# A change to a kernel

A Trainium2 kernel in Tile. Each change is traced through the code before it is run; then its result is given, and at the end why.

## The inputs

From the reference program:

~~~python
D_MODEL = 2048
BATCH = 1
SEQ = 128
DEPTH = 1
DEC_BATCH = 1
DEC_SEQ = 512
PAST_LEN = 128
GRID_W = 64
MLA_HEADS = 8
QK_NOPE = 128
QK_ROPE = 64
V_HEAD = 128
Q_LORA = 512
KV_LORA = 256
MLA_WIDTH = MLA_HEADS * V_HEAD
ROPE_AXIS_FREQS = QK_ROPE // 4
ROPE_THETA = 10000.0
Q_BLOCK = 128
RWKV_HEADS = 16
RWKV_HEAD = 64
RWKV_WIDTH = RWKV_HEADS * RWKV_HEAD
DECAY_LORA = 64
ICLR_LORA = 64
GATE_LORA = 128
MIX_WIDTH = MLA_WIDTH + RWKV_WIDTH
OFF_KV = Q_LORA
OFF_KR = OFF_KV + KV_LORA
OFF_RW = OFF_KR + QK_ROPE
RW_COLS = 3 * RWKV_WIDTH + DECAY_LORA + ICLR_LORA + GATE_LORA
IN_COLS = OFF_RW + RW_COLS
D_FF = ((8 * D_MODEL + 3 * 256 - 1) // (3 * 256)) * 256
LN_EPS = 1e-5
RMS_EPS = 1e-6
GN_EPS = 64e-5
ALPHA = (2.0 * DEPTH) ** 0.25
BETA = (8.0 * DEPTH) ** -0.25
kernel_name = "hymba_mla_rwkv7_flow_step"
F32 = jnp.float32
~~~

The reference program's inputs, by name, type and shape:

~~~text
x_prompt: float32 [1, 128, 2048]
x_sample: float32 [1, 512, 2048]
cache_ckv: float32 [1, 1, 128, 256]
cache_krope: float32 [1, 1, 128, 64]
state_wkv_fwd: float32 [1, 1, 16, 64, 64]
state_wkv_bwd: float32 [1, 1, 16, 64, 64]
c: float32 [1, 2048]
c_ctx: float32 [2048]
w_mod: float32 [1, 2048, 12288]
b_mod: float32 [1, 12288]
w_in: float32 [1, 2048, 4160]
q_norm_g: float32 [1, 512]
kv_norm_g: float32 [1, 256]
w_uq: float32 [1, 512, 1536]
w_uk: float32 [1, 256, 1024]
w_uv: float32 [1, 256, 1024]
tok_shift_mu: float32 [1, 3328]
w0_fwd: float32 [1, 1024]
w_up_fwd: float32 [1, 64, 1024]
a0_fwd: float32 [1, 1024]
a_up_fwd: float32 [1, 64, 1024]
w0_bwd: float32 [1, 1024]
w_up_bwd: float32 [1, 64, 1024]
a0_bwd: float32 [1, 1024]
a_up_bwd: float32 [1, 64, 1024]
g_up: float32 [1, 128, 1024]
k_k: float32 [1, 1024]
k_a: float32 [1, 1024]
r_k: float32 [1, 1024]
gn_g: float32 [1, 1024]
gn_b: float32 [1, 1024]
w_out: float32 [1, 2048, 2048]
ln1_g: float32 [1, 2048]
ln1_b: float32 [1, 2048]
w_ffn_gate: float32 [1, 2048, 5632]
w_ffn_up: float32 [1, 2048, 5632]
w_ffn_down: float32 [1, 5632, 2048]
ln2_g: float32 [1, 2048]
ln2_b: float32 [1, 2048]
~~~

## The kernel

This version passes the check below. Parts that the changes do not touch are left out, as marked.

~~~python
import math
from contextlib import ExitStack
import concourse.bass as bass
import concourse.tile as tile
from concourse import mybir
from concourse._compat import with_exitstack
F32 = mybir.dt.float32
F32R = mybir.dt.float32r
AF = mybir.ActivationFunctionType
ALU = mybir.AluOpType
AX = mybir.AxisListType
PSUM = bass.MemoryType.PSUM
P = 128
NS = 512
NP = 128
NT = NS + NP
HN = NT // 2
NK = NT + NP
HK = NK // 2
D = 2048
KT = D // P
FF = 5632
NFF = FF // P
NPAIR = 8
C = 64
NCH = NT // C
NWIN = 33
ALPHA = 2.0 ** 0.25
LN_EPS = 1e-5
RMS_EPS = 1e-6
GN_EPS = 64e-5
EXPH = math.exp(-0.5)
VEC = {}
_off = 0
for _n, _w in (("bmod", 192), ("qg", 4), ("kvg", 2), ("mu", 26), ("w0", 16), ("a0", 16), ("kk", 8), ("ka", 8),
               ("rk", 8), ("gng", 8), ("gnb", 8), ("ln1g", 16), ("ln1b", 16), ("ln2g", 16), ("ln2b", 16)):
    VEC[_n] = (_off, _w)
    _off += _w
NV = _off
CST = {}
_off = 0
for _n, _w in (("ident", 128), ("gmask", 128), ("lmask", 32), ("par", 2), ("blk", 128), ("cen", 128), ("blk2", 2), ("sel", 2),
               ("ones", 1), ("rot", 128), ("rst", 320)):
    CST[_n] = (_off, _w)
    _off += _w
NC_ = _off
N_S = 12
N_E = 3
N_W = 6
HSC = 1.2
N_RAW = 4
N_WS = 2
N_PART = 6
W_HOP = 1.6
M_HOP = 5.0
N_A = 20
N_K = 9
N_F = 63
N_Q = 4
N_R = 10
NORM1 = "TG"
NORM2 = "GTGV"
class Tensor:
    def __init__(self, eng):
        self.eng, self.now = eng, 0.0
    def matmul(self, out, lhsT, rhs, start, stop):
        n = 1
        for s in rhs.shape[1:]:
            n *= s
        k, m = lhsT.shape[0], lhsT.shape[-1]
        if rhs.dtype == F32R and n >= 256:
            t = n
        else:
            t = 4 * max(n, 16) * (0.25 if m <= 32 and n > 64 else 0.7 if m <= 32 else 0.8 if m <= 64 else 1.0)
        self.now += t / 2400.0
        self.eng.matmul(out, lhsT, rhs, start=start, stop=stop)
    def transpose(self, out, x, ident):
        self.now += 0.11
        self.eng.transpose(out, x, ident)
class Job:
    def __init__(self, gen, rank):
        self.gen, self.rank, self.ready, self.done, self.result = gen, rank, 0.0, False, None
class Jobs:
    def __init__(self, pe):
        self.pe, self.live = pe, []
    def spawn(self, gen, rank):
        job = Job(gen, rank)
        job.ready = self.pe.now
        self.live.append(job)
        return job
    def step(self):
        free = [j for j in self.live if not isinstance(j.ready, Job) or j.ready.done]
        for j in free:
            if isinstance(j.ready, Job):
                j.ready = self.pe.now
        now = max(self.pe.now, min(j.ready for j in free))
        job = min((j for j in free if j.ready <= now), key=lambda j: j.rank)
        self.pe.now = now
        try:
            w = next(job.gen)
            job.ready = w if isinstance(w, Job) else self.pe.now + w
        except StopIteration as e:
            job.done, job.result = True, e.value
            self.live.remove(job)
    def run(self, until=None):
        while self.live and not (until and until.done):
            self.step()
@with_exitstack
def step_kernel(ctx: ExitStack, tc: tile.TileContext, a: dict, o: dict, upto: int = 99, npairs: int = NPAIR, dbg=None):
    nc = tc.nc
    V, A, G, DMA = nc.vector, nc.scalar, nc.gpsimd, nc.sync
    T = Tensor(nc.tensor)
    cp = ctx.enter_context(tc.tile_pool(name="cp", bufs=1))
    sctx = ExitStack()
    sp = sctx.enter_context(tc.tile_pool(name="sp", bufs=1))
    acc_ps = sctx.enter_context(tc.tile_pool(name="accps", bufs=2, space=PSUM))
    m_ps = sctx.enter_context(tc.tile_pool(name="mps", bufs=3, space=PSUM))
    dram = ctx.enter_context(tc.tile_pool(name="dram", bufs=1, space=bass.MemoryType.DRAM))
    uid = [0]
    def nm(s):
        uid[0] += 1
        return f"{s}_{uid[0]}"
    def tile_(name, n, tag, bufs, dtype=F32):
        return sp.tile([P, n], dtype, tag=tag, name=nm(name), bufs=bufs)
    rctx = ExitStack()
    rp = rctx.enter_context(tc.tile_pool(name="rp", bufs=1))
    def rtile(name, n, tag, bufs, dtype=F32):
        return rp.tile([P, n], dtype, tag=tag, name=nm(name), bufs=bufs)
    def slot(name, dtype=F32):
        return rtile(name, NT, "s", N_S, dtype)
    def edge(name):
        return tile_(name, 644, "e", N_E)
    def half(name):
        return rtile(name, HN, "h", 1)
    def half5(name):
        return rtile(name, 512, "h5", 4)
    def small(name, n=16):
        return tile_(name, n, "sm", 16)
    def acc():
        return acc_ps.tile([P, 2, 512], F32, tag="acc", name=nm("acc"))
    def mps():
        return m_ps.tile([P, 512], F32, tag="m", name=nm("m"))
    def xps():
        return m_ps.tile([P, 512], F32, tag="x", name=nm("x"), bufs=1)
    vec = cp.tile([P, NV], F32, name="vec")
    DMA.dma_start(out=vec, in_=a["vecs"])
    cst = sp.tile([P, NC_], F32, name="cst")
    DMA.dma_start(out=cst, in_=a["consts"])
    def vcol(name, i=0, n=1):
        return vec[:, VEC[name][0] + i: VEC[name][0] + i + n]
    def con(name):
        return cst[:, CST[name][0]: CST[name][0] + CST[name][1]]
    ident = con("ident")
    mhalf = cp.tile([P, 16], F32, name="mhalf")
    G.memset(mhalf, -0.5)
    def tt(eng, out, x, y, op):
        eng.tensor_tensor(out=out, in0=x, in1=y, op=op)
    def ts(eng, out, x, s1, s2=None, op0=ALU.mult, op1=ALU.add):
        if s2 is None:
            eng.tensor_scalar(out=out, in0=x, scalar1=s1, scalar2=None, op0=op0)
        else:
            eng.tensor_scalar(out=out, in0=x, scalar1=s1, scalar2=s2, op0=op0, op1=op1)
    def stt(out, x, s, y, op0, op1):
        V.scalar_tensor_tensor(out=out, in0=x, scalar=s, in1=y, op0=op0, op1=op1)
    def act(out, x, f, bias=0.0, scale=1.0):
        A.activation(out, x, f, bias=bias, scale=scale)
    def derived(name, src, n, s1, s2):
        t = cp.tile([P, n], F32, name=name)
        ts(V, t, src, s1, s2)
        return t
    mu_h = derived("mu_h", vcol("mu", 0, 26), 26, 0.5, 0.0)
    mu_c = derived("mu_c", vcol("mu", 0, 26), 26, -1.0, 1.0)
    w0_h = derived("w0_h", vcol("w0", 0, 16), 16, 0.5, 0.0)
    a0_h = derived("a0_h", vcol("a0", 0, 16), 16, 0.5, 0.0)
    ka_h = derived("ka_h", vcol("ka", 0, 8), 8, 0.5, 0.0)
    ka_c = derived("ka_c", vcol("ka", 0, 8), 8, -0.5, 1.0)
    def load_raw(src):
        raw = tile_("raw", 512, "raw", N_RAW)[:, :src.shape[-1]]
        DMA.dma_start(out=raw, in_=src)
        return raw
    def split_w(r):
        n = r.shape[-1]
        hi = tile_("whi", 512, "whi", N_WS, F32R)[:, :n]
        lo = tile_("wlo", 512, "wlo", N_WS, F32R)[:, :n]
        A.copy(hi, r)
        tt(V, lo, r, hi.bitcast(F32), ALU.subtract)
        return hi, lo
    def split_x(x, mk, n=NT):
        hi, lo = mk("xh", F32R), mk("xl", F32R)
        A.copy(hi[:, :n], x)
        tt(V, lo[:, :n], x, hi[:, :n].bitcast(F32), ALU.subtract)
        return hi, lo
    def mm3(ps, w, cols, x, first, last):
        (wh, wl), (xh, xl) = w, x
        for i, (ww, xx) in enumerate(((wh, xh), (wh, xl), (wl, xh))):
            for h in range(2):
                T.matmul(ps[:, h, :HN], ww[:, cols: cols + P], xx[:, h * HN: h * HN + HN],
                         start=first and i == 0, stop=last and i == 2)
            yield 0.0
    def granule(ps, w, g, xs):
        for k in range(4):
            kt = g * 4 + k
            yield from mm3(ps, w, k * P, xs[kt], kt == 0, kt == len(xs) - 1)
    class Weights:
        def __init__(self, srcs):
            self.srcs = iter(srcs)
            self.raw, self.ahead = None, None
            self.get()
            self.get()
        def get(self):
            w, self.ahead = self.ahead, None if self.raw is None else split_w(self.raw)
            src = next(self.srcs, None)
            self.raw = None if src is None else load_raw(src)
            return w
    def big(ps, ws, xs):
        for g in range(len(xs) // 4):
            yield from granule(ps, ws.get(), g, xs)
    def tiles(srcs, n, g0=0):
        return (src[g0 + g] for src in srcs for g in range(n))
    def run(gen):
        for _ in gen:
            pass
    def pv(ps):
        return ps[:, :, :HN]
    def sv(s):
        return s[:, :NT].rearrange("p (h n) -> p h n", h=2)
    mod = cp.tile([P, 96, 2], F32, name="mod")
    def wmod_pairs(n):
        for k in range(0, KT, 2):
            raw = rtile("wm", 2 * NT, "w", N_W)[:, :1024].rearrange("p (k c) -> p k c", k=2)
            DMA.dma_start(out=raw, in_=a["w_mod"][n, k: k + 2].rearrange("k p c -> p k c"))
            yield raw[:, 0]
            yield raw[:, 1]
    def wmod_ahead(n):
        raw = [load_raw(a["w_mod"][n, kt]) for kt in range(2)]
        for kt in range(KT):
            yield raw.pop(0)
            if kt + 2 < KT:
                raw.append(load_raw(a["w_mod"][n, kt + 2]))
    def wmod_chunk(n, raws=wmod_ahead):
        ps = xps()
        for kt, raw in enumerate(raws(n)):
# ... lines 243 to 261 left out
    def mcol(kind, kt, cond):
        return mod[:, kind * 16 + kt, cond: cond + 1]
    def modulate(x, h, mk, ks, kc, kt):
        ts(V, h[:, :NS], x[:, :NS], mcol(kc, kt, 0), mcol(ks, kt, 0))
        ts(V, h[:, NS:NT], x[:, NS:NT], mcol(kc, kt, 1), mcol(ks, kt, 1))
        return split_x(h[:, :NT], mk)
    hctx = ExitStack()
    hp = hctx.enter_context(tc.tile_pool(name="hp", bufs=1))
    ct = hp.tile([P, KT, 2], F32, name="ct")
    DMA.dma_start(out=ct, in_=a["cT"])
    cs = hp.tile([P, KT, 32], F32, name="cs")
    G.memset(cs, 0.0)
    ctt = hp.tile([P, KT, 2], F32, name="ctt")
# ... lines 275 to 277 left out
    def hslot(name, dtype=F32):
        return hp.tile([P, NT], dtype, tag="hs", name=nm(name), bufs=32)
    rkv_d = [[dram.tile([P, NT], F32, name=f"rkv{i}{j}") for j in range(3)] for i in range(npairs)]
    att_d = [dram.tile([P, NT], F32, name=f"att{j}") for j in range(7)]
    mix_d = [dram.tile([P, NT], F32, name=f"mix{j}") for j in range(16)]
    x2_d = [dram.tile([P, NT], F32, name=f"xx{j}") for j in range(16)]
    def long(name):
        return rtile(name, 2 * NT, "w", N_W)
# ... lines 286 to 299 left out
    xw, xa, xl = (rp.tile([P, NT], F32R, name=n) for n in ("xw", "xa", "xl"))
    sg_d = dram.tile([P, NT], F32, name="sg_d")
# ... lines 302 to 304 left out
    order = ExitStack()
    order.enter_context(tc.manual_schedule(engines={mybir.EngineType.PE}))
    def first_mods():
        for n in range(4):
            yield from wmod_chunk(n, wmod_pairs)
            yield from wmod_chunk(4 + n, wmod_pairs)
            for kt in range(4 * n, 4 * n + 4):
                x, h = slot("x"), edge("h")
                DMA.dma_start(out=x, in_=a["xT"][kt])
                h1.append(modulate(x, h, hslot, 0, 1, kt))
    done = {"pair": 0}
    def shifted(f, p0, p1, mk=edge):
        i, j = divmod(f - 2, 3)
        for cols, t in token_shift(p0, p1, f, mk):
            DMA.dma_start(out=rkv_d[i][j][:, cols], in_=t)
        done["pair"] = (f - 1) // 3
    def low_rank():
        for cols, t in token_shift(ps0[:, 0, :HN], ps0[:, 1, :HN], 0):
            act(t[0:64], t[0:64], AF.Tanh)
            t2 = long("tx")[:, cols]
            DMA.dma_start(out=t2[64:128], in_=t[0:64])
            DMA.dma_start(out=t2[0:64], in_=t[64:128])
            A.copy(xw[0:64, cols], t[0:64])
            A.copy(xw[64:128, cols], t2[64:128])
            A.copy(xa[0:64, cols], t2[0:64])
            A.copy(xa[64:128, cols], t[64:128])
            tt(V, xl[0:64, cols], t[0:64], xw[0:64, cols].bitcast(F32), ALU.subtract)
            tt(V, xl[64:128, cols], t[64:128], xa[64:128, cols].bitcast(F32), ALU.subtract)
    def gate_input():
        for cols, t in token_shift(ps1[:, 0, :HN], ps1[:, 1, :HN], 1):
            act(t, t, AF.Tanh, scale=0.5)
            ts(V, t, t, 0.5, 0.5)
            DMA.dma_start(out=sg_d[:, cols], in_=t)
# ... lines 338 to 383 left out
    def rows(h):
        return slice(64 * h, 64 * h + 64)
    def ch(t):
        return t.rearrange("p (c t) -> p c t", t=C)
    def cc(e):
        return slice(e * C, e * C + C)
    def hrow(h):
        return rows(1 - h)
    def wide(name):
        return rtile(name, 2 * NT, "w", N_W).rearrange("p (c b t) -> p c b t", b=2, t=C)
    def h10(t):
        return t.rearrange("p (c t) -> p c t", t=32)
    nd_bufs = [rp.tile([P, 512], F32, name=f"nd{i}") for i in range(1)]
    u_bufs = [rp.tile([P, NT], F32, name=f"uf{i}") for i in range(1)]
# ... lines 398 to 407 left out
        tb = rtile("it", 272, "it", 1)
# ... lines 409 to 442 left out
        def d32(lhs, rhs):
            ps = mps()
            for e, b in blocks:
                pr = slice(32 * b, 32 * b + 32)
                T.matmul(ps[pr, 32 * e: 32 * e + 32], lhs(pr, e, b), rhs[pr, e, :], start=True, stop=True)
            return h10(ps[:, :HN])
# ... lines 449 to 478 left out
    SPL = ((0, 384), (384, 256))
    def stat_cols(sq, rhs, n, bank=mps):
        ps = bank()
        for c in range(5):
            T.matmul(ps[:, c * n: c * n + n], sq[:, c * P: c * P + P], rhs, start=True, stop=True)
        return ps
    def spread(st, n, ps2=None):
        outs = []
        w_ = P // n
        for q, (c0, w) in enumerate(SPL):
            ps = mps() if ps2 is None else ps2[:, q, :]
            for j in range(w // P):
                c = c0 // P + j
                for e in range(n):
                    lhs = st[:, c * n + e: c * n + e + 1].broadcast_to([P, w_])
                    T.matmul(ps[w_ * e: w_ * e + w_, j * P: j * P + P], lhs, ident, start=True, stop=True)
            outs.append(ps)
        return outs
    def rpow(src, n, eps, scale, floor=False):
        st = small("st")
        if floor:
            ts(V, st[:, :n], src, eps, None, ALU.max)
        else:
            ts(V, st[:, :n], src, scale, eps)
        rt = small("rt")
        tt(G, rt[:, :n], st[:, :n], mhalf[:, :n], ALU.pow)
        return rt
    def nat(d, j):
        h = j if d == 0 else 1 - j
        return slice(h * HN, h * HN + HN)
    def view(t, d, j):
        v = t[:, nat(d, j)]
        return v if d == 0 else v[:, ::-1]
    def rwkv_load(i):
        sh = {"carry": rtile("cy", 2 * C, "cy", 1)}
        raw = load_raw(a["lora"][i])
# ... lines 515 to 533 left out
    HV = [slice(0, HN), slice(HN, NT)]
# ... lines 535 to 569 left out
    def rwkv_prep(i, j, sh, u):
        r, kk = sh["r"], sh["kk"]
        ld, ta, dd, nb = (u.pop(n) for n in ("ld", "ta", "dd", "nb"))
        nk = u["nk"] = wide("nk")
        pr = u["pr"] = [wide("pr") for _ in range(2)]
        dd5 = ch(dd)
        for h in range(2):
            rh = rows(h)
            stt(nk[rh, :, h, :], ch(nb)[rh], -0.5, ch(ld)[rh], ALU.mult, ALU.mult)
            tt(V, nk[rh, :, 1 - h, :], ch(ta)[rh], ch(ld)[rh], ALU.mult)
            for d in range(2):
                es = slice(5 * d, 5 * d + 5)
                kv_, rv_ = (ch(t[rh, nat(d, j)]) for t in (kk, r))
                if d == 1:
                    kv_, rv_ = kv_[:, ::-1, ::-1], rv_[:, ::-1, ::-1]
                tt(V, pr[h][rh, es, 0, 1:C], kv_[:, :, 1:C], dd5[rh, es, 0:C - 1], ALU.mult)
                A.copy(pr[h][rh, es, 0, 0:1], kv_[:, :, 0:1])
                tt(G, pr[h][rh, es, 1, :], rv_, dd5[rh, es, :], ALU.mult)
        vr = u["vr"] = half("vr")
        A.copy(vr, view(sh["v"], 1, j))
        yield HOP["vr"]
    def rwkv_grams(i, j, sh, u):
        nk, pr, v = u["nk"], u["pr"], sh["v"]
        sv_, zv, bk = u["sv"], u["zv"], u["bk"] = wide("sv"), wide("zv"), wide("bk")
        for d in range(2):
            src = v[:, nat(0, j)] if d == 0 else u["vr"]
            es = slice(5 * d, 5 * d + 5)
            ps = mps()
            for c in range(5):
                for h in range(2):
                    T.matmul(ps[hrow(h), cc(c)], src[rows(h), cc(c)], ident[rows(h), rows(h)], start=True, stop=True)
            for h in range(2):
                A.copy(sv_[hrow(h), es, h, :], ch(ps[hrow(h), :HN]))
                V.tensor_copy(zv[hrow(h), es, h, :], ch(ps[hrow(h), :HN]))
            yield 0.0
        yield HOP["nk"]
        for e0, n in EG:
            ps = mps()
            for e in range(n):
                T.transpose(ps[:, e * P: e * P + P], nk[:, e0 + e].rearrange("p b t -> p (b t)"), ident)
            A.copy(bk[:, e0: e0 + n].rearrange("p c b t -> p (c b t)"), ps[:, :n * P])
            yield 0.0
        yield HOP["pr"]
        mab, mrb = u["mab"], u["mrb"] = ch(slot("mab")), ch(slot("mrb"))
        for e0, n in EG:
            es = slice(e0, e0 + n)
            for h in range(2):
                ps = mps()
                for e in range(n):
                    T.matmul(ps[:, e * P: e * P + P], nk[rows(h), e0 + e].rearrange("p b t -> p (b t)"),
                             pr[h][rows(h), e0 + e].rearrange("p b t -> p (b t)"), start=True, stop=True)
                ps4 = ps[:, :n * P].rearrange("p (c b t) -> p c b t", b=2, t=C)
                q = 1 - h
                A.copy(mab[rows(h), es], ps4[rows(h), :, 0, :])
                tt(V, pr[h][rows(q), es].rearrange("p c b t -> p c (b t)"),
                   ps4[rows(q)].rearrange("p c b t -> p c (b t)"),
                   con("gmask")[rows(q)].unsqueeze(1).broadcast_to([C, n, P]), ALU.mult)
                tt(V, mrb[rows(h), es], ps4[rows(h), :, 1, :],
                   con("gmask")[rows(h), C:].unsqueeze(1).broadcast_to([C, n, C]), ALU.mult)
                yield HOP["gram"]
    EG = ((0, 4), (4, 4), (8, 2))
    AFTER = {(0, 0): ("next", "next", "next", "next", "carry"), (0, 1): ("next", "final", "next", "next", "carry"),
             (1, 0): ("next", "next", None, "next", "final"), (1, 1): ("next", "next", "next", "next", None)}
    def rwkv_chain(i, j, sh, u):
        sv_, zv, bk, mrb, pr, dc, cy = u["sv"], u["zv"], u["bk"], u["mrb"], u["pr"], u["dc"], sh["carry"]
        def lanes(t, h, e):
            return t[rows(h), e: e + 6: 5, h, :]
        def lane2(t, h):
            return t[rows(h), :2 * C].rearrange("p (d v) -> p d v", v=C)
        if j == 0:
            sh["fs"] = rtile("fs", 2 * C, "fs", 2)
            sh["y"] = slot("y")
        for h in range(2):
            if j == 0:
                for d, e in ((0, 0), (1, 7)):
                    DMA.dma_start(out=sv_[rows(h), e, h, :], in_=a["states"][d, i, rows(h)])
                G.memset(sv_[rows(h), 5, h, :], 0.0)
            else:
                G.tensor_copy(lanes(sv_, h, 0), lane2(cy, h))
                G.memset(sv_[rows(h), 3, h, :], 0.0)
        for e in range(5):
            px = mps()
            for d in range(2):
                for h in range(2):
                    T.matmul(px[rows(h), cc(d)], pr[h][:, 5 * d + e, 0, :], sv_[:, 5 * d + e, h, :], start=True, stop=True)
            xs = rtile("xs", 2 * C, "xs", 2)
            A.copy(xs, px[:, :2 * C])
            yield HOP["x"]
            psg = mps()
            for d in range(2):
                for h in range(2):
                    T.matmul(psg[rows(h), cc(d)], u["u"][rows(h), cc(5 * d + e)], xs[rows(h), cc(d)], start=True, stop=True)
            A.copy(lanes(zv, 0, e), lane2(psg, 0))
            V.tensor_copy(lanes(zv, 1, e), lane2(psg, 1))
            yield HOP["s"]
            to = [AFTER[j, d][e] for d in range(2)]
            ds = [d for d in range(2) if to[d]]
            pn = mps()
            for d in ds:
                for h in range(2):
                    T.matmul(pn[rows(h), cc(d)], bk[:, 5 * d + e, h, :], zv[:, 5 * d + e, h, :], start=True, stop=True)
            sd = rtile("sd", 2 * C, "xs", 2)
            n = len(ds)
            for h in range(2):
                rh = rows(h)
                es = slice(5 * ds[0] + e, 5 * ds[-1] + e + 1, 5)
                dv = slice(ds[0] * C, ds[-1] * C + C)
                s2 = sd[rh, dv].rearrange("p (d v) -> p d v", v=C)
                tt(V, s2, pn[rh, dv].rearrange("p (d v) -> p d v", v=C), sv_[rh, es, h, :], ALU.add)
                dcb = dc[rh, es].unsqueeze(2).broadcast_to([C, n, C])
                if len(set(to[d] for d in ds)) == 1:
                    dst = lanes(sv_, h, e + 1) if to[ds[0]] == "next" and n == 2 else \
                        sv_[rh, 5 * ds[0] + e + 1: 5 * ds[0] + e + 2, h, :] if to[ds[0]] == "next" else \
                        (cy if to[ds[0]] == "carry" else sh["fs"])[rh, dv].rearrange("p (d v) -> p d v", v=C)
                    tt(V, dst, s2, dcb, ALU.mult)
                else:
                    for q, d in enumerate(ds):
                        dst = sv_[rh, 5 * d + e + 1, h, :] if to[d] == "next" else sh["fs"][rh, cc(d)]
                        tt(V, dst, s2[:, q], dcb[:, q], ALU.mult)
            yield HOP["p"] if e < 4 else 0.0
        if j == 1:
            DMA.dma_start(out=o["states"][i], in_=sh["fs"])
        y = sh["y"]
        for d in range(2):
            ps = mps()
            for c in range(5):
                e = 5 * d + c
                oc, ms = (c, slice(0, C)) if d == 0 else (4 - c, slice(None, None, -1))
                for h in range(2):
                    T.matmul(ps[rows(h), cc(oc)], sv_[:, e, h, :], pr[h][:, e, 1, :][:, ms], start=True, stop=False)
                for h in range(2):
                    T.matmul(ps[rows(h), cc(oc)], zv[rows(h), e, h, :], mrb[rows(h), e, :][:, ms], start=False, stop=True)
            if j == 0:
                A.copy(y[:, nat(d, j)], ps[:, :HN])
            else:
                tt(V, y[:, nat(d, j)], ps[:, :HN], y[:, nat(d, j)], ALU.add)
            yield 0.0
    def rwkv_bonus(i, sh):
        r, v, ks = (sh[n] for n in ("r", "v", "ks"))
        stt(ks, ks, vcol("rk", i), r, ALU.mult, ALU.mult)
        yield HOP["p"]
        for hs in HV:
            ps = mps()
            T.matmul(ps[:, :HN], con("blk"), ks[:, hs], start=True, stop=True)
            tt(V, ks[:, hs], ps[:, :HN], v[:, hs], ALU.mult)
            yield HOP["bank"]
    def rwkv_post(i, sh):
        ks, y = sh["ks"], sh["y"]
        gw = rtile("gw", P, "gw", 1)
        DMA.dma_start(out=gw, in_=a["g_up"][i])
        ysq, sg = slot("ysq"), slot("sg")
        DMA.dma_start(out=sg, in_=sg_d)
        for hs in HV:
            ps = mps()
            T.matmul(ps[:, :HN], con("cen"), y[:, hs], start=True, stop=True)
            act(ysq[:, hs], ps[:, :HN], AF.Square)
            V.tensor_copy(y[:, hs], ps[:, :HN])
            yield HOP["bank"]
        yield HOP["x"]
        ss = stat_cols(ysq, con("blk2"), 2)
        rn = rpow(ss[:, :10], 10, GN_EPS, 1.0 / 64)
        yield HOP["pow"]
        for (c0, w), ps in zip(SPL, spread(rn, 2)):
            tt(V, y[:, c0: c0 + w], y[:, c0: c0 + w], ps[:, :w], ALU.mult)
        act(y, y, AF.Identity, bias=vcol("gnb", i), scale=vcol("gng", i))
        tt(G, y, y, ks, ALU.add)
        for hs in HV:
            ps = mps()
            T.matmul(ps[:, :HN], gw, sg[:, hs], start=True, stop=True)
            tt(V, y[:, hs], y[:, hs], ps[:, :HN], ALU.mult)
            yield HOP["bank"]
        DMA.dma_start(out=mix_d[8 + i], in_=y)
    def rwkv():
        def start(i):
            while done["pair"] <= i:
                yield 1.0
            sh = yield from rwkv_load(i)
            u = yield from rwkv_decays(i, 0, sh)
            return sh, u
        def beside_first(i, sh, last):
            if last:
                yield from rwkv_post(*last)
            return sh, (yield from rwkv_decays(i, 1, sh))
        def beside_second(i, sh):
            yield from rwkv_bonus(i, sh)
            if i + 1 < npairs:
                return (yield from start(i + 1))
        sh, u = yield from start(0)
        last = None
        for i in range(npairs):
            for j in range(2):
                yield from rwkv_prep(i, j, sh, u)
                yield from rwkv_grams(i, j, sh, u)
                side = jobs.spawn(beside_second(i, sh) if j else beside_first(i, sh, last), 1)
                u["u"] = yield from inverse(u["mab"])
                yield from rwkv_chain(i, j, sh, u)
                last = (i, sh)
                yield side
                if side.result:
                    sh, u = side.result
        yield from rwkv_post(*last)
    def wmods(first):
        yield first
        for n in range(8, 24):
            yield from wmod_chunk(n)
    HOP = {"load": 4.0, "pow": 3.2, "bank": 0.3, "vr": 1.0, "nk": 2.0, "pr": 2.0, "gram": 0.3, "inv": 12.0, "d32": 1.0,
           "d32b": 1.6, "d64": 1.2, "x": 0.4, "s": 0.5, "p": 0.9}
    HOP = {k: v * HSC for k, v in HOP.items()}
    mods = jobs.spawn(first_mods(), 2)
    if upto >= 2:
        jobs.spawn(rwkv(), 0)
    mg = jobs.spawn(main(), 4)
    if upto >= 3:
        wm = jobs.spawn(wmods(mods), 2)
    jobs.run(mg)
    if upto >= 3:
        jobs.run(wm)
    hctx.close()
    if upto < 3:
        jobs.run()
        order.close()
        if dbg and "rw" in dbg:
            t = edge("dbg")
            DMA.dma_start(out=t[:, :NT], in_=mix_d[8])
            DMA.dma_start(out=dbg["rw"], in_=t[:, :NT])
        rctx.close()
        return
    SCALE = 1.0 / math.sqrt(192.0)
    actx = ExitStack()
    wctx = ExitStack()
    ap_ = actx.enter_context(tc.tile_pool(name="ap", bufs=1, reuse_waits="tile"))
    def aslot(name, dtype=F32):
        return ap_.tile([P, NT], dtype, tag="as", name=nm(name), bufs=N_A)
    def kslot(name, dtype=F32):
        return ap_.tile([P, NK], dtype, tag="ak", name=nm(name), bufs=N_K)
    def rms(j0, n, gname, width, mk):
        raw = []
        ssum = aslot("ssum")
        for j in range(n):
            t = mk("araw")
            DMA.dma_start(out=t[:, :NT], in_=att_d[j0 + j])
            raw.append(t)
            if j == 0:
                act(ssum, t[:, :NT], AF.Square)
            else:
                q = aslot("q2")
                act(q, t[:, :NT], AF.Square)
                tt(G, ssum, ssum, q, ALU.add)
        yield 5.0
        ss = stat_cols(ssum, con("ones"), 1, xps)
        rn = rpow(ss[:, :5], 5, RMS_EPS, 1.0 / width)
        yield 3.2
        pss = spread(rn, 1, acc())
        for j in range(n):
            for (c0, w), ps in zip(SPL, pss):
                stt(raw[j][:, c0: c0 + w], raw[j][:, c0: c0 + w], vcol(gname, j), ps[:, :w], ALU.mult, ALU.mult)
        return raw
    def attention():
        qn = [split_x(t, aslot) for t in (yield from rms(0, 4, "qg", 512, aslot))]
        ckv = yield from rms(4, 2, "kvg", 256, kslot)
        cks = []
        for j in range(2):
            c = ckv[j]
            A.copy(c[:, NT:NK], c[:, NS:NT])
            DMA.dma_start(out=o["ckv"][j], in_=c[:, NT:NK])
            DMA.dma_start(out=c[:, NS:NT], in_=a["ckv_c"][:, j, :])
            hi, lo = kslot("ch", F32R), kslot("cl", F32R)
            A.copy(hi, c)
            tt(V, lo, c, hi.bitcast(F32), ALU.subtract)
            cks.append((hi, lo))
        del ckv, c
        cosn, sinn = edge("cos"), edge("sin")
        DMA.dma_start(out=cosn[:, :NS], in_=a["rope"][0])
        DMA.dma_start(out=sinn[:, :NS], in_=a["rope"][1])
        def rope(x):
            ps = mps()
            T.matmul(ps, con("rot"), x[:, :NS], start=True, stop=True)
            t = aslot("rp")
            tt(V, t[:, :NS], ps, sinn[:, :NS], ALU.mult)
            tt(G, x[:, :NS], x[:, :NS], cosn[:, :NS], ALU.mult)
            tt(V, x[:, :NS], x[:, :NS], t[:, :NS], ALU.add)
        krs = kslot("krs")
        DMA.dma_start(out=krs[:, :NS], in_=att_d[6][:, :NS])
        DMA.dma_start(out=krs[:, NS:NT], in_=a["kr_c"])
        DMA.dma_start(out=krs[:, NT:NK], in_=att_d[6][:, NS:NT])
        DMA.dma_start(out=o["krope"], in_=krs[0:64, NT:NK])
        yield 6.0
        rope(krs)
        yield 0.0
        aw = Weights([x for i in range(4) for x in (a["w_uq"][8 + i], a["w_uv"][i], a["w_uq"][2 * i], a["w_uk"][2 * i],
                                                    a["w_uq"][2 * i + 1], a["w_uk"][2 * i + 1])])
        def uq():
            ps = acc()
            w = aw.get()
            for k in range(4):
                yield from mm3(ps, w, k * P, qn[k], k == 0, k == 3)
            q = aslot("q")
            act(sv(q), pv(ps), AF.Copy, scale=SCALE)
            return q
        def keys():
            wh, wl = aw.get()
            ps = acc()
            for k in range(2):
                xh, xl_ = cks[k]
                for i, (w, x) in enumerate(((wh, xh), (wh, xl_), (wl, xh))):
                    for h in range(2):
                        T.matmul(ps[:, h, :HK], w[:, k * P: k * P + P], x[:, h * HK: h * HK + HK], start=k + i == 0, stop=k * i == 2)
                    yield 0.0
            kT = kslot("kT")
            A.copy(kT.rearrange("p (h n) -> p h n", h=2), ps[:, :, :HK])
            return kT
        def values_of_pair():
            wh, wl = aw.get()
            vs = [kslot("vS"), kslot("vS")]
            for c0, n in ((0, 4), (4, 2)):
                ps = acc()
                for c in range(n):
                    i = 0
                    for k in range(2):
                        ws_ = slice(256 * k, 256 * k + 256)
                        ks_ = slice((c0 + c) * P, (c0 + c) * P + P)
                        for x, w in ((cks[k][0], wh), (cks[k][1], wh), (cks[k][0], wl)):
                            T.matmul(ps[:, c // 2, 256 * (c % 2): 256 * (c % 2) + 256], x[:, ks_], w[:, ws_], start=i == 0, stop=i == 5)
                            i += 1
                    yield 0.0
                for h in range(2):
                    (V.tensor_copy if h else A.copy)(
                        vs[h][:, c0 * P: (c0 + n) * P].rearrange("p (q c d) -> p q c d", q=n // 2, c=2),
                        ps[:, :n // 2, :].rearrange("p q (c h d) -> p q c h d", c=2, h=2)[:, :, :, h, :])
            return vs
        def softmax(ps, p):
            sm = small("smx")
            V.tensor_reduce(out=sm[:, 0:1], in_=ps, op=ALU.max, axis=AX.XY, negate=True)
            A.activation(p, ps, AF.Exp, bias=sm[:, 0:1], scale=1.0, accum_out=sm[:, 1:2])
            V.reciprocal(sm[:, 2:3], sm[:, 1:2])
            return sm[:, 2:3]
        heads = {}
        def prepare(hd):
            if hd % 2 == 0:
                qr = yield from uq()
                vs = yield from values_of_pair()
                rope(qr)
            else:
                qr, vs = (heads[hd - 1][n] for n in ("qr", "vs"))
            q = yield from uq()
            kT = yield from keys()
            heads[hd] = dict(q=q, qr=qr, kT=kT, vs=vs, vS=vs[hd % 2], out=aslot("att"))
        def scores(hd, qb):
            hh, rr = heads[hd], rows(hd % 2)
            qs = slice(qb * P, qb * P + P)
            ps = acc()
            for hf in range(2):
                hs = slice(hf * HN, hf * HN + HN)
                T.matmul(ps[:, hf, :HN], hh["q"][:, qs], hh["kT"][:, hs], start=True, stop=False)
                T.matmul(ps[:, hf, :HN], hh["qr"][rr, qs], krs[rr, hs], start=False, stop=True)
                yield 0.0
            p = aslot("P")
            rc = softmax(pv(ps), sv(p))
            ts(G, p, p, rc, 0.0)
            return p
        def prompt_scores(hd):
            hh, rr = heads[hd], rows(hd % 2)
            ps = mps()
            T.matmul(ps[:, :P], hh["q"][:, NS:NT], hh["kT"][:, NT:NK], start=True, stop=False)
            T.matmul(ps[:, :P], hh["qr"][rr, NS:NT], krs[rr, NT:NK], start=False, stop=True)
            p = hh["pp"] = ap_.tile([P, 2 * P], F32, tag="pp", name=nm("pp"), bufs=1)
            rc = softmax(ps[:, :P].unsqueeze(1), p[:, :P].unsqueeze(1))
            ts(G, p[:, :P], p[:, :P], rc, 0.0)
        def prompt_turn(hd):
            p = heads[hd]["pp"]
            ps = mps()
            T.transpose(ps[:, :P], p[:, :P], ident)
            A.copy(p[:, P:2 * P], ps[:, :P])
        def prompt_values(hd):
            hh = heads[hd]
            ps = mps()
            T.matmul(ps[:, :P], hh["vS"][:, NT:NK], hh["pp"][:, P:2 * P], start=True, stop=True)
            A.copy(hh["out"][:, NS:NT], ps[:, :P])
        def turned(p):
            pt = aslot("PT")
            pp = acc()
            for h_, (c0, w) in enumerate(SPL):
                for c in range(w // P):
                    T.transpose(pp[:, h_, c * P: c * P + P], p[:, c0 + c * P: c0 + c * P + P], ident)
            for h_, (c0, w) in enumerate(SPL):
                (V.tensor_copy if h_ else A.copy)(pt[:, c0: c0 + w], pp[:, h_, :w])
            return pt
        def values(hd, qb, pt):
            hh = heads[hd]
            qs = slice(qb * P, qb * P + P)
            if qb == 0:
                hh["po"] = xps()
            for c in range(5):
                T.matmul(hh["po"][:, qs], hh["vS"][:, c * P: c * P + P], pt[:, c * P: c * P + P], start=c == 0, stop=c == 4)
            if qb == 3:
                A.copy(hh["out"][:, :NS], hh["po"])
                DMA.dma_start(out=mix_d[hd], in_=hh["out"])
        yield from prepare(0)
        ps_ = [(yield from scores(0, 0)), (yield from scores(0, 1))]
        for n in range(32):
            hd, qb = divmod(n, 4)
            if n + 2 >= 32:
                yield 3.0
            pt = turned(ps_.pop(0))
            yield 0.0
            if qb == 1 and hd < 7:
                yield from prepare(hd + 1)
            if n + 2 < 32:
                ps_.append((yield from scores(*divmod(n + 2, 4))))
            if qb < 3:
                (prompt_scores, prompt_turn, prompt_values)[qb](hd)
            if n + 2 >= 32:
                yield 1.5
            values(hd, qb, pt)
            yield 0.0
    def gated(ps, f, kind, res, out):
        g = [mcol(kind, f, cnd) for cnd in range(2)]
        stt(out[:, 0:320], ps[:, 0, :320], g[0], res[:, 0:320], ALU.mult, ALU.add)
        stt(out[:, 320:512], ps[:, 1, :192], g[0], res[:, 320:512], ALU.mult, ALU.add)
        stt(out[:, 512:640], ps[:, 1, 192:320], g[1], res[:, 512:640], ALU.mult, ALU.add)
    def wout_half():
        wp = wctx.enter_context(tc.tile_pool(name="wp", bufs=1, reuse_waits="tile"))
        def wslot(name, dtype=F32, tag="ws", bufs=16):
            return wp.tile([P, NT], dtype, tag=tag, name=nm(name), bufs=bufs)
        ms = []
        for j in range(8):
            t = wslot("mx", F32, "wx", 4)
            DMA.dma_start(out=t, in_=mix_d[j])
            ms.append(split_x(t, wslot))
        ws = Weights(tiles([a["w_out"][f] for f in range(KT)], 2))
        yield 3.0
        for f in range(KT):
            x = wslot("xr", F32, "wx", 4)
            DMA.dma_start(out=x, in_=a["xT"][f])
            ps = acc()
            yield from big(ps, ws, ms)
            gated(ps, f, 2, x, x)
            DMA.dma_start(out=x2_d[f], in_=x)
    def second():
        yield from attention()
        actx.close()
        yield from wout_half()
    jobs.spawn(second(), 3)
    jobs.run()
    order.close()
    wctx.close()
    rctx.close()
    if dbg and "mix" in dbg:
        for j in range(16):
            t = edge("dbg")
            DMA.dma_start(out=t[:, :NT], in_=mix_d[j])
            DMA.dma_start(out=dbg["mix"][j], in_=t[:, :NT])
    sctx.close()
    if upto < 4:
        return
    fp = ctx.enter_context(tc.tile_pool(name="fp", bufs=1, reuse_waits="tile"))
    b_ps = ctx.enter_context(tc.tile_pool(name="bps", bufs=8, space=PSUM))
    def ftile(name, n, tag, bufs, dtype=F32):
        return fp.tile([P, n], dtype, tag=tag, name=nm(name), bufs=bufs)
    def fslot(name, dtype=F32):
        return ftile(name, NT, "fs", N_F, dtype)
    def tmp(name, dtype=F32):
        return ftile(name, HN, "ev", 8, dtype)
    def bank():
        return b_ps.tile([P, 512], F32, tag="b", name=nm("b"))
    idn = fp.tile([P, P], F32, name="idn")
    DMA.dma_start(out=idn, in_=a["consts"][:, CST["ident"][0]: CST["ident"][0] + P])
    one = fp.tile([P, P], F32, name="one")
    G.memset(one, 1.0)
    H1, H2 = slice(0, HN), slice(HN, NT)
    def split_to(x, hi, lo):
        A.copy(hi, x)
        tt(V, lo, x, hi.bitcast(F32), ALU.subtract)
    def operands(n, first, eng=V):
        out = [None] * n
        def second(b1, b2):
            p1, h2_, l2_ = fslot("p1", F32R), fslot("p2", F32R), fslot("p2", F32R)
            split_to(b1[:, H1], p1[:, H1], p1[:, H2])
            tt(G, b1[:, H1], b1[:, H2], b1[:, H1], ALU.subtract)
            split_to(b2, h2_, l2_)
            tt(G, b1[:, H2], b2[:, H2], b1[:, H2], ALU.subtract)
            return b1, b2, p1, h2_, l2_
        def third(b1, b2, p1, h2_, l2_):
            ht, lt, hu, lu = fslot("t1", F32R), fslot("t1", F32R), fslot("t2", F32R), fslot("t2", F32R)
            split_to(b1, ht, lt)
            tt(eng, b2[:, H2], b2[:, H2], b1[:, H1], ALU.subtract)
            tt(eng, b2[:, H1], b2[:, H1], b2[:, H2], ALU.subtract)
            split_to(b2, hu, lu)
            return {1: (p1[:, H1], p1[:, H2]), 2: (h2_[:, H1], l2_[:, H1]), 3: (h2_[:, H2], l2_[:, H2]),
                    5: (ht[:, H1], lt[:, H1]), 7: (ht[:, H2], lt[:, H2]), 6: (hu[:, H2], lu[:, H2]), 4: (hu[:, H1], lu[:, H1])}
        for t in range(n + 2):
            if t < n:
                out[t] = first(t)
            if 0 <= t - 1 < n:
                out[t - 1] = second(*out[t - 1])
            if 0 <= t - 2 < n:
                out[t - 2] = third(*out[t - 2])
        return out
    ORDER = (1, 6, 7, 5, 2, 4, 3)
    class Quads:
        def __init__(self, gen):
            self.gen = gen(self)
            self.buf = []
            for _ in range(N_Q - 1):
                self.push()
        def push(self):
            u = next(self.gen, None)
            if u is not None:
                self.buf.append(u)
        def get(self):
            self.push()
            return self.buf.pop(0)
        def load(self, src):
            w = src.shape[-1]
            raw = ftile("raw", 512, "raw", N_R)[:, :w]
            DMA.dma_start(out=raw, in_=src)
            return raw
        def split(self, r):
            w = r.shape[-1]
            hi, lo = ftile("qh", 512, "qh", N_Q, F32R)[:, :w], ftile("ql", 512, "ql", N_Q, F32R)[:, :w]
            split_to(r, hi, lo)
            return hi, lo
        def plain(self, srcs):
            raw = []
            srcs = list(srcs)
            for n in range(len(srcs) + 4):
                if n < len(srcs):
                    raw.append(self.load(srcs[n]))
                if n >= 4:
                    yield self.split(raw.pop(0))
        def units(self, pairs):
            nxt = None
            for n, src in enumerate(pairs):
                ng = src.shape[1]
                gs = range(ng)
                q = nxt or {}
                nxt = {}
                for k in (0, 2, 3, 1):
                    for g in gs:
                        if (k, g) not in q:
                            q[k, g] = self.load(src[k, g])
                def ahead(k):
                    if n + 1 < len(pairs):
                        for g in range(pairs[n + 1].shape[1]):
                            nxt[k, g] = self.load(pairs[n + 1][k, g])
                for g in gs:
                    yield self.split(q[0, g])
                s3 = {}
                for g in gs:
                    s3[g] = ftile("raw", 512, "raw", N_R)[:, :src.shape[-1]]
                    tt(G, s3[g], q[0, g], q[2, g], ALU.subtract)
                    tt(V, q[2, g], q[2, g], q[3, g], ALU.add)
                    tt(V, q[0, g], q[2, g], q[0, g], ALU.subtract)
                    yield self.split(q[0, g])
                for g in gs:
                    yield self.split(s3.pop(g))
                ahead(0)
                for g in gs:
                    yield self.split(q.pop((2, g)))
                ahead(2)
                for g in gs:
                    yield self.split(q[1, g])
                    tt(G, q[1, g], q[1, g], q.pop((0, g)), ALU.subtract)
                for g in gs:
                    yield self.split(q.pop((3, g)))
                ahead(3)
                for g in gs:
                    yield self.split(q.pop((1, g)))
                ahead(1)
    def strassen(qs, ops, ng, out):
        npr = len(ops) // ng
        for m in ORDER:
            ps = bank()[:, :HN]
            for g in range(ng):
                wh, wl = qs.get()
                for k in range(npr):
                    xh, xl_ = ops[g * npr + k][m]
                    cs_ = slice(k * P, k * P + P)
                    for i, (w, x) in enumerate(((wh, xh), (wh, xl_), (wl, xh))):
                        T.matmul(ps, w[:, cs_], x, start=i + k + g == 0, stop=i == 2 and k == npr - 1 and g == ng - 1)
            if m == 1:
                u1 = tmp("u1")
                A.copy(u1, ps)
            elif m == 6:
                u2 = tmp("u2")
                tt(V, u2, ps, u1, ALU.add)
            elif m == 7:
                u3 = tmp("u3")
                tt(V, u3, ps, u2, ALU.add)
            elif m == 5:
                tt(V, u2, ps, u2, ALU.add)
                out(1, 1, ps, u3)
            else:
                out(*{2: (0, 0, ps, u1), 4: (1, 0, ps, u3), 3: (0, 1, ps, u2)}[m])
    def gated(kind, f, zz):
        def out(m, n, ps, u):
            c = tmp("c")
            tt(V, c, ps, u, ALU.add)
            for o_, w, cnd in ((0, 192, 0), (192, 128, 1)) if n else ((0, HN, 0),):
                z = zz[m][:, n * HN + o_: n * HN + o_ + w]
                stt(z, c[:, o_: o_ + w], mcol(kind, f + m, cnd), z, ALU.mult, ALU.add)
        return out
    class Norm:
        def __init__(self):
            self.s1 = self.s2 = self.c = None
        def add(self, z):
            if self.c is None:
                self.c = fslot("nc")
                for hs in (H1, H2):
                    ps = bank()
                    T.matmul(ps[:, :HN], one, z[:, hs], start=True, stop=True)
                    act(self.c[:, hs], ps[:, :HN], AF.Copy, scale=1.0 / P)
                self.s1, self.s2 = fslot("ns1"), fslot("ns2")
                tt(V, self.s1, z, self.c, ALU.subtract)
                act(self.s2, self.s1, AF.Square)
            else:
                d, q = fslot("nd"), fslot("nq")
                tt(V, d, z, self.c, ALU.subtract)
                act(q, d, AF.Square)
                tt(G, self.s1, self.s1, d, ALU.add)
                tt(V, self.s2, self.s2, q, ALU.add)
        def done(self, eps):
# ... lines 1192 to 1213 left out
    def normed(z, how, mean, rstd):
        if how != "T":
            tt(G if how == "G" else V, z, z, mean, ALU.add)
            tt(V, z, z, rstd, ALU.mult)
            return
        for hs in (H1, H2):
            ps = bank()[:, :HN]
            T.matmul(ps, idn, z[:, hs], start=True, stop=False)
            T.matmul(ps, one[0:1, :], mean[0:1, hs], start=False, stop=True)
            tt(V, z[:, hs], ps, rstd[:, hs], ALU.mult)
    NF2 = NFF // 2
    h_d = [dram.tile([P, NT], F32, name=f"hd{j}") for j in range(NFF)]
    z_d = [dram.tile([P, NT], F32, name=f"zd{j}") for j in range(16)]
# ... lines 1227 to 1231 left out
    def sequence(q):
        yield from q.plain(a["w_out"][f][2 + g] for f in range(KT) for g in range(2))
        yield from q.units(w_pairs)
    qs = Quads(sequence)
    def loaded(src, name):
        t = fslot(name)
        DMA.dma_start(out=t, in_=src)
        return t
# ... lines 1240 to 1293 left out
        def gate(m, n, ps, u):
            t = s[m][:, n * HN: n * HN + HN]
            tt(V, t, ps, u, ALU.add)
            act(t, t, AF.Silu)
        def up(m, n, ps, u):
            t, c = s[m][:, n * HN: n * HN + HN], tmp("c")
            tt(V, c, ps, u, ALU.add)
            tt(G, t, t, c, ALU.mult)
# ... lines 1302 to 1328 left out
def _constants():
    import numpy as np
    c = np.zeros((P, NC_), np.float32)
    def put(name, m):
        c[:, CST[name][0]: CST[name][0] + CST[name][1]] = m
# ... lines 1334 to 1360 left out
    cos = np.tile(np.cos(ang.astype(np.float64)).T, (4, 1))
    sin = np.tile(np.sin(ang.astype(np.float64)).T, (4, 1))
# ... lines 1363 to 1372 left out
    def ftiles(w):
        k, f = w.shape
        return ca(w.reshape(k // 512, 4, P, f // P, P).transpose(3, 0, 2, 1, 4).reshape(f // P, k // 512, P, 512))
# ... lines 1376 to 1378 left out
    def rw_order(m):
        parts = [m[..., 3072:3200], m[..., 3200:3328]]
        for i in range(NPAIR):
            parts += [m[..., 1024 * j + P * i: 1024 * j + P * i + P] for j in range(3)]
        return parts
    out["w_in"] = ftiles(np.concatenate(rw_order(rw) + [q, kv, kr, kr], 1))
    def cols(v):
        return v.reshape(-1, P).T
# ... lines 1387 to 1408 left out
    def quads(w, n):
        k, f = w.shape
        w = w.reshape(k // (2 * n * P), n, 2, P, f // (2 * P), 2, P)
        return ca(w.transpose(4, 5, 2, 0, 3, 1, 6).reshape(f // (2 * P), 4, k // (2 * n * P), P, n * P))
# ... lines 1413 to 1420 left out
_OUTS = {"yT": (KT, P, NT), "ckv": (2, P, P), "krope": (64, P), "states": (NPAIR, P, 2, C)}
def kernel(**inputs):
# ... lines 1423 to 1427 left out
    for name, v in _layout(inputs).items():
        arrays[f"in_{name}_dram"] = v
        a[name] = nc.dram_tensor(f"in_{name}_dram", v.shape, F32, kind="ExternalInput").ap()
    for name, shape in _OUTS.items():
        o[name] = nc.dram_tensor(f"out_{name}_dram", shape, F32, kind="ExternalOutput").ap()
# ... lines 1433 to 1442 left out
~~~

## The check

Each version is built for the chip and then run in the instruction-level simulator with its race detector on. The run must end, and the outputs must be finite and agree with the reference within bounds. A version can fail by a data race, a semaphore race, a deadlock, NaN or inf, wrong values, a read of memory that it has not written, or a refusal by the build. The simulator fills memory that was never written with NaN and refuses most reads of bytes that still belong to an earlier tile. Tile gives a tile its slot at its first write; tiles of one tag take their slots in the order in which the code first writes them, while other ready work may be reordered; a deadlock over slots is found when the kernel is built.

## Change 1, to the kernel above

~~~diff
--- before.py
+++ after.py
@@ -54,7 +54,7 @@
 W_HOP = 1.6
 M_HOP = 5.0
 N_A = 20
-N_K = 9
+N_K = 7
 N_F = 63
 N_Q = 4
 N_R = 10
@@ -1023,7 +1023,7 @@
     if upto < 4:
         return
     fp = ctx.enter_context(tc.tile_pool(name="fp", bufs=1, reuse_waits="tile"))
-    b_ps = ctx.enter_context(tc.tile_pool(name="bps", bufs=8, space=PSUM))
+    b_ps = ctx.enter_context(tc.tile_pool(name="bps", bufs=8, space=PSUM, reuse_waits="tile"))
     def ftile(name, n, tag, bufs, dtype=F32):
         return fp.tile([P, n], dtype, tag=tag, name=nm(name), bufs=bufs)
     def fslot(name, dtype=F32):
~~~

### Trace

1. Hunks, in order.
 - `N_K = 9` becomes `N_K = 7`. This is the `bufs` of tag `"ak"` in pool `ap`, so it governs every `kslot(...)`, a `[P, NK]` tile with NK = 768.
 - `b_ps`, 8 PSUM banks of tag `"b"`, gains `reuse_waits="tile"`. It serves `bank()` in the section after attention. No shape or index changes.

2. Every `kslot` call, in the order of first writes:
 - `rms(4, 2, "kvg", 256, kslot)`: `t = mk("araw")`, twice (tiles 1, 2).
 - In `for j in range(2)`: `hi, lo = kslot("ch", F32R), kslot("cl", F32R)`, four tiles (3 to 6).
 - `krs = kslot("krs")` (tile 7).
 - `values_of_pair`: `vs = [kslot("vS"), kslot("vS")]` (tiles 8, 9 on the first trip).
 - `keys`: `kT = kslot("kT")` (tile 10 on the first trip).

3. First trips with seven slots. Tiles 1 to 7 fill slots 0 to 6. Tiles 1 and 2 are `ckv[0]` and `ckv[1]`. Their last accesses are the DMA to `o["ckv"][j]`, the cache load, `A.copy(hi, c)` and `tt(V, lo, c, ...)`, none of which needs an `ak` tile after tile 7. They release, so tiles 8 and 9 take slots 0 and 1. The two `vS` evacuations can proceed.

4. Tile 10, `kT` of head 0: does any of the seven occupants release before its first write, `A.copy(kT.rearrange(...), ps[:, :, :HK])`? The occupants are four `cks` tiles, `krs` and two `vS`.
 - `cks`: `keys()` reads `xh, xl_ = cks[k]` in every `prepare`, through `prepare(7)`; `values_of_pair` also reads them for heads 2, 4, 6. Those calls come after `scores(0, 0)`.
 - `krs`: read by `T.matmul(ps[:, hf, :HN], hh["qr"][rr, qs], krs[rr, hs], ...)` in every `scores`, up to head 7.
 - `vs[0]`: read by `values(0, qb, pt)` and `prompt_values(0)`. The first needs `pt = turned(ps_.pop(0))`, hence `p` from `scores(0, 0)`.
 - `vs[1]`: read by `values(1, ...)`, later still.
 None is finished at this point.

5. Could PE run those readers ahead of `kT`? PE is under `tc.manual_schedule(engines={mybir.EngineType.PE})`, so its order is the order of the code. The next PE reader after `keys` is `scores(0, 0)`, whose first matmul takes `hh["kT"][:, hs]`. It needs the `A.copy` into `kT`, which needs a slot, which needs a release by a PE instruction behind that matmul. Even without a fixed PE order, the softmax result and `values` depend on `kT` by data. The cycle closes on every schedule.

6. Does the same count condemn nine slots? There, tile 10 has two spare places (4 + 1 + 2 = 7 held), so `kT0` fits, and `kT1` at n = 1 makes nine. At n = 5, `prepare(2)` brings two new `vS` and `kT2`. By then `kT0` (last read in `scores(0, 3)`) and `vs[0]` (last read in `values(0, 3)`) are free and go to the two new `vS`. `kT2` waits for `kT1`, whose last reader `scores(1, 3)` comes next on PE and does not read `kT2`. It takes the other `acc` buffer of two, so PE goes on, `kT1` releases, and the `A.copy` follows. Nine therefore works by a wait that resolves; seven has none that resolves.

7. Could the `del ckv, c` line or Python lifetime free more? It drops only `ckv`, already counted as released in step 3. `cks` and `krs` stay held by their later accesses. Nothing else uses tag `"ak"`.

8. The second hunk: `reuse_waits="tile"` on a PSUM pool. The argument name already stands on `ap`, `wp` and `fp`, so the name is known; its effect on PSUM is not shown in the printed lines. Each `bank()` tile is written by PE matmuls and read by ACT or VectorE, for example `A.copy(u1, ps)`. The Trainium skill's PSUM page requires different engines' accesses to one bank and quadrant to be ordered. A wait on the earlier tile's release would supply that order, and the hunk alters no access. No fault follows from the printed lines here, and this section comes after attention.

9. Weighing. The decisive fault is the slot cycle at head 0's `kT`: seven long-lived `ak` tiles hold all seven slots, and every release lies behind a reader of `kT`. It is certain on every schedule and independent of the left-out lines. The forecast is a deadlock over slots, found when the kernel is built.

Verdict before the run: it deadlocks (chance of passing: 2 in 100).

### Result

The version deadlocked.

~~~text
DeadlockException: Deadlock detected!
Tile it_2385_13781 (needed by I-13782, InstMemset from kernel.py::409) is waiting for a slot of tag 'it' of pool 'rp' (bufs=1); all of that tag's slots are held by it_2203_12815.
Tile gw_2744_15732 (needed by I-15733, InstDMACopy from kernel.py::719) is waiting for a slot of tag 'gw' of pool 'rp' (bufs=1); all of that tag's slots are held by gw_2400_13823.
Tile kT_2091_12201 (needed by I-12202, InstTensorCopy from kernel.py::879) is waiting for a slot of tag 'ak' of pool 'ap' (bufs=7); all of that tag's slots are held by ch_2003_11750, ch_2005_11757, cl_2004_11751, cl_2006_11758, krs_2009_11765, vS_2055_11944, vS_2056_11945.
Tile whi_2132_12419 (needed by I-12421, InstTensorCopy from kernel.py::185) is waiting for a slot of tag 'whi' of pool 'sp' (bufs=2); all of that tag's slots are held by whi_2079_12078, whi_2121_12354.
Tile raw_2228_12898 (needed by I-12899, InstDMACopy from kernel.py::179) is waiting for a slot of tag 'raw' of pool 'sp' (bufs=4); all of that tag's slots are held by raw_2123_12358, raw_2134_12423, raw_2198_12761, raw_2221_12868.
Tile pr_2164_12598 (needed by I-12603, InstTensorCopy from kernel.py::586) is waiting for a slot of tag 'w' of pool 'rp' (bufs=6); all of that tag's slots are held by bk_1999_11706, nk_2163_12597, pr_1991_11674, pr_1992_11675, sv_1997_11704, zv_1998_11705.
If the tiles on a line above must be live at the same time, raise bufs= for their tag or give some of them another tag.
  line 1433, in kernel: with tile.TileContext(nc, schedule_with_timeline_sim=True) as tc:
~~~

## Why change 1 failed

Another version passed the same check. Against the failing version:

~~~diff
--- before.py
+++ after.py
@@ -54,7 +54,7 @@
 W_HOP = 1.6
 M_HOP = 5.0
 N_A = 20
-N_K = 7
+N_K = 9
 N_F = 63
 N_Q = 4
 N_R = 10
@@ -760,6 +760,7 @@
             for j in range(2):
                 yield from rwkv_prep(i, j, sh, u)
                 yield from rwkv_grams(i, j, sh, u)
+                print("UNIT", i, j, round(T.now,1))
                 side = jobs.spawn(beside_second(i, sh) if j else beside_first(i, sh, last), 1)
                 u["u"] = yield from inverse(u["mab"])
                 yield from rwkv_chain(i, j, sh, u)
~~~

Tag `"ak"` has `N_K = 7` slots. The two `ckv` tiles release after `tt(V, lo, c, hi.bitcast(F32), ALU.subtract)` and the cache transfers. Before head 0's `kT` is written, seven others are held: four split tiles from `hi, lo = kslot("ch", F32R), kslot("cl", F32R)`, one `krs` and two `vS`, so 4 + 1 + 2 = 7. The message lists exactly these as blocking `kT_2091_12201`, needed by I-12202.

None can release first. `scores(0, 0)` starts with a matmul that reads `hh["kT"]`. `krs` is read in every `scores`. Each `vS` is read by `values` and `prompt_values`, which need the softmax result. The `cks` tiles are read again by every later `keys()`. PE keeps code order under `manual_schedule`, so all these readers stand behind a matmul that waits for `kT`.

The rule, from the check's description and the message, is that a tile takes its slot at its first write and waits while all slots of its tag are held. The lines on `whi`, `raw`, `it`, `gw` and `w` are likely consequences of the stalled PE order.

`N_K = 9` cures it: head 0's `kT` is the eighth held tile and head 1's the ninth. Head 2's `kT` waits for head 1's, which `scores(1, 3)` releases without needing the new one. The same lines stood in the passing kernel, protected by those two slots.

On a chip. The build stops while the instructions are being ordered, so no program exists and nothing reaches a chip.

The trace in hindsight. The forecast was right. Steps 4 and 5 decided it: seven occupants recounted against the code, and no reader able to release one ahead of `scores(0, 0)`. The message names the same seven tiles and the same waiting `kT`.

Step 6's recount of nine slots holds, including the reuse of head 0's `kT` and `vs[0]` by the next pair, and the other version's pass agrees with it. Step 8 left open what `reuse_waits="tile"` does on the PSUM pool. The listed repair raises `N_K`, and the version with it passed, while the argument is not among the repaired lines shown. No step rested on a left-out line.

To carry over. When a change lowers `bufs` of a tag shared by long-lived and rotating tiles, count the tiles still held at each first write, and check that some holder's last reader can run without the waiting tile, given the fixed PE order.
